# A change to a kernel

A Trainium2 kernel in Tile. Each change is traced through the code before it is run; then its result is given, and at the end why.

## The inputs

From the reference program:

~~~python
D_MODEL = 2048
BATCH = 1
SEQ = 256
DEPTH = 1
N_HEADS = 16
QK_NOPE_DIM = 128
ROPE_DIM = 64
V_HEAD_DIM = 128
Q_LORA_RANK = 512
KV_LORA_RANK = 512
MLA_WIDTH = N_HEADS * V_HEAD_DIM
CONV_WIDTH = D_MODEL
CONV_K = 3
ROPE_THETA = 10000.0
RMS_EPS = 1e-6
BLOCK_Q = 128
IN_SPLIT = [
    Q_LORA_RANK,
    KV_LORA_RANK,
    ROPE_DIM,
    MLA_WIDTH,
    CONV_WIDTH,
    CONV_WIDTH,
    CONV_WIDTH,
    CONV_WIDTH,
    D_MODEL,
    D_MODEL,
]
IN_TOTAL = sum(IN_SPLIT)
kernel_name = "hybrid_mla_shortconv_gated_merge"
_drawn_inputs = setup_inputs
def setup_inputs(seed: int = 0) -> dict:
    key = jax.random.key(seed)
    ks = jax.random.split(key, 16)
    f32 = jnp.float32
    def w(k, shape, fan_in):
        return jax.random.normal(k, shape, f32) * (fan_in ** -0.5)
    def gain(k, n):
        return 1.0 + 0.02 * jax.random.normal(k, (n,), f32)
    x = jax.random.normal(ks[0], (BATCH, SEQ, D_MODEL), f32)
    start = jax.random.randint(ks[1], (BATCH, 1), 0, 1024, dtype=jnp.int32)
    positions = start + jnp.arange(SEQ, dtype=jnp.int32)[None, :]
    return {
        "x": x,
        "positions": positions,
        "pre_norm_g": gain(ks[2], D_MODEL),
        "w_in": w(ks[3], (D_MODEL, IN_TOTAL), D_MODEL),
        "q_a_norm_g": gain(ks[4], Q_LORA_RANK),
        "w_q_b": w(ks[5], (Q_LORA_RANK, N_HEADS * (QK_NOPE_DIM + ROPE_DIM)), Q_LORA_RANK),
        "kv_a_norm_g": gain(ks[6], KV_LORA_RANK),
        "w_kv_b": w(ks[7], (KV_LORA_RANK, N_HEADS * (QK_NOPE_DIM + V_HEAD_DIM)), KV_LORA_RANK),
        "conv_w": w(ks[8], (CONV_K, CONV_WIDTH), CONV_K),
        "w_o_mla": w(ks[9], (MLA_WIDTH, D_MODEL), MLA_WIDTH),
        "w_o_conv": w(ks[10], (CONV_WIDTH, D_MODEL), CONV_WIDTH),
        "w_out": w(ks[11], (D_MODEL, D_MODEL), D_MODEL),
        "post_norm_g": gain(ks[12], D_MODEL),
    }
def setup_inputs(seed=0):
    import zlib
    import numpy as np
    out = dict(_drawn_inputs(seed))
    spreads = {}
    factors = {'q_a_norm_g': 8.0, 'kv_a_norm_g': 8.0, 'post_norm_g': 4.103}
    for name, (base, spread) in spreads.items():
        noise = np.random.default_rng([zlib.crc32(name.encode()), seed]).standard_normal(out[name].shape)
        drawn = base * np.exp(spread * noise) if base else spread * noise
        out[name] = __import__('jax').numpy.asarray(drawn.astype(out[name].dtype))
    for name, factor in factors.items():
        out[name] = (out[name] * factor).astype(out[name].dtype)
    return out
~~~

## The kernel

This version passes the check below. Parts that the changes do not touch are left out, as marked.

~~~python
import math
from contextlib import ExitStack
import numpy as np
import concourse.bass as bass
import concourse.tile as tile
from concourse import mybir
from concourse._compat import with_exitstack
from concourse.masks import make_causal_mask, make_identity
F32 = mybir.dt.float32
F32R = mybir.dt.float32r
I32 = mybir.dt.int32
AF = mybir.ActivationFunctionType
ALU = mybir.AluOpType
PSUM = bass.MemoryType.PSUM
P = 128
S = 256
NT = S // P
D = 2048
KD = D // P
H = 16
DN = 128
DR = 64
DV = 128
R = 512
KR = R // P
HG = 2
NG = H // HG
HV = 4
NV = H // HV
EPS = 1e-6
SCALE = 1.0 / math.sqrt(DN + DR)
MASKED = -3e38
UNIT = 2048
LINE = 32
HALF = UNIT // 2
SQ = S // 4
XW = S + R
PAIRS = KD // 2
FAST = (0, 3, 5, 7)
PV = {}
# ... lines 41 to 47 left out
PV_N = _at
def _two_pi():
    from fractions import Fraction
    return Fraction("6.28318530717958647692528676655900576839433879875021164195")
def _parts_exact(bits, n):
    from fractions import Fraction
    x = _two_pi()
    out = []
    for _ in range(n):
        e = math.frexp(float(x))[1]
        q = Fraction(2) ** (e - bits)
        c = (x / q).__floor__() * q
        out.append(float(c))
        x -= c
    return out
FINE = _parts_exact(9, 7)
COARSE = _parts_exact(16, 3)
_terms = [(2.0**29 * c, 0, c) for c in FINE] + [(2.0**14 * c, 1, c) for c in FINE]
TERMS = [(w, c) for m, w, c in sorted(_terms, reverse=True) if m > 2.0**-29]
@with_exitstack
def tile_layer(ctx: ExitStack, tc: tile.TileContext, xw, w0, xb, x, pos, pvec, post_g, wc, wz, wcv, wkr, wqk, wqr, wv, cwr, wd, wp, wo, out):
    nc = tc.nc
    def matmul(*a, **kw):
        return tc.keep_in_program_order(nc.tensor.matmul(*a, **kw))
    const = ctx.enter_context(tc.tile_pool(name="const", bufs=1))
    top = ctx.enter_context(tc.tile_pool(name="top", bufs=1, side="right"))
    ssq = top.tile([P, NT, LINE // 2], F32, name="ssq")
    part = top.tile([P, LINE], F32, name="part")[:, :NT]
    row_s = [top.tile([P, LINE], F32, name=f"fss{t}")[:, :1] for t in range(NT)]
    row_r = [top.tile([P, LINE], F32, name=f"frr{t}")[:, :1] for t in range(NT)]
    ident = top.tile([P, P], F32, name="ident")
    top.tile([P, 184 - P], F32, name="top_pad")
    wpool = ctx.enter_context(tc.tile_pool(name="wpool", bufs=1))
    psum = ctx.enter_context(tc.tile_pool(name="psum", bufs=1, space=PSUM))
    dram = ctx.enter_context(tc.tile_pool(name="dram", bufs=1, space=bass.MemoryType.DRAM))
    plan = []
    def add(ap, width=UNIT):
        plan.append((ap, width))
        return len(plan) - 1
    u_qa = [add(xw[i - 3] if i > 2 else None, 2 * XW) for i in range(KD // 2)]
    u_ckv = [add(wc[k]) for k in range(4)]
    u_kr = add(wkr, HALF)
# ... lines 90 to 103 left out
    for i, j in order:
        if i == "z":
            u_gate[j // 4][j % 4] = add(wz[j // 4, j % 4])
        elif i in ("a", "r", "v"):
            u_grp[i, j] = add({"a": wqk, "r": wqr, "v": wv}[i][j], R if i == "r" else UNIT)
        else:
            u_head[i][j] = add(wcv[i, j])
    pair_order = {(n, c): list(range(PAIRS)) for n in range(4) for c in range(2)}
    pair_order[0, 0] = [1, 2, 4, 0, 6, 3, 5, 7]
    for b in ((1, 0), (1, 1)):
        pair_order[b] = [0, 1, 3, 2, 5, 4, 7, 6]
    pair_order[3, 0] = [0, 1, 3, 4, 2, 6, 5, 7]
    pair_order[3, 1] = [0, 1, 3, 4, 2, 6, 5, 7]
    fast = {(n, c): FAST[: {(0, 0): 2, (0, 1): 3}.get((n, c), 4)] for n in range(2) for c in range(2)}
    fast.update({(2, 0): (4, 6), (2, 1): (4, 6, 2), (3, 0): (2, 5), (3, 1): (2, 5)})
    u_d, seven = {}, set()
    for n in range(4):
        for c in range(2):
            for k in pair_order[n, c]:
                u_d[n, c, k] = add(wd[n, c, k])
                if k in fast[n, c]:
                    seven.add(u_d[n, c, k])
    out_fast = (3, 5, 7)
    u_pair, u_out = {}, {}
    out_order = [f"p{k}" for k in range(PAIRS)] + [f"c{k}" for k in range(4)]
    for kind, k in out_order:
        k = int(k)
        if kind == "p":
            u_pair[k] = add(wp[k])
        else:
            u_out[2, k] = add(wo[0, k])
    seven.update(u_pair[k] for k in out_fast)
    u_out.update({(3, kk): add(wo[1, kk]) for kk in range(4)})
    raws, splits, early = {}, {}, {}
    pinned = {"on": False}
    between_halves = {}
    done = {"raw": 0, "split": 0}
    def load_raw(i):
        ap, w = plan[i]
        t = early.get(i)
        if t is None:
            t = wpool.tile([P, UNIT], F32, name=f"raw{i}", tag="raw", bufs=3)
        if i == 0:
            pieces = [(S, XW, w0), (XW, 2 * XW, xb[0])]
        elif i in (1, 2):
            pieces = [(j * XW, (j + 1) * XW, xb[2 * i - 1 + j]) for j in range(2)]
        else:
            pieces = [(0, w, ap)]
        for a, b, piece in pieces:
            nc.sync.dma_start(out=t[:, a:b], in_=piece)
        raws[i] = t
        if i == u_qa[5]:
            tc.keep_in_program_order(nc.sync.dma_start(out=tables_pi, in_=pos))
        if i == u_ckv[1]:
            tc.keep_in_program_order(nc.sync.dma_start(out=x_tok, in_=x))
    def split_unit(i):
        t, w = raws.pop(i), plan[i][1]
        parts, close = [], None
        if i == u_kr:
            t = t[:, :w].rearrange("p (k c) -> p k c", k=KD)
            for h in range(2):
                both = wpool.tile([P, HALF], F32R, name=f"whi{i}_{h}", tag="whi", bufs=5)
                both = both[:, :].rearrange("p (k j c) -> p k j c", k=KD // 2, j=2)
                ks = slice(h * KD // 2, (h + 1) * KD // 2)
                split_act(both[:, :, 0], both[:, :, 1], t[:, ks])
                parts.append(both.rearrange("p k j c -> p k (j c)"))
            splits[i] = parts
            return
        if i <= u_qa[-1]:
            hi, lo = (wpool.tile([P, HALF], F32R, name=f"{o}{i}", tag=o, bufs=5) for o in ("whi", "wlo"))
            for j in range(2):
                k, o = 2 * i + j, j * XW
                src = x_first if k == 0 else t[:, o : o + S]
                split_scaled(x_both, src, k)
                split_act(hi[:, j * R : (j + 1) * R], lo[:, j * R : (j + 1) * R], t[:, o + S : o + XW], True)
            splits[i] = [(hi, lo)]
            return
        if i in seven:
            splits[i] = split_seven(i, t)
            return
        for h in range(0, w, HALF):
            n = min(HALF, w - h)
            if u_out[3, 0] <= i < u_out[3, 3]:
                pool = op if i == u_out[3, 2] else op_w
                hi, lo = (pool.tile([P, HALF], F32R, name=f"w{o}{i}_{h}") for o in ("hi", "lo"))
            else:
                hi = wpool.tile([P, HALF], F32R, name=f"whi{i}_{h}", tag="whi", bufs=5)
                lo = wpool.tile([P, HALF], F32R, name=f"wlo{i}_{h}", tag="wlo", bufs=5)
            split_act(hi[:, :n], lo[:, :n], t[:, h : h + n], i == u_head[0][1], i in (u_grp["r", 0], u_grp["v", 0], u_head[0][0]))
            parts.append((hi, lo))
            if not h and i in between_halves:
                close = between_halves.pop(i)()
        if close is not None:
            close()
        splits[i] = parts
    def split_seven(i, t):
        hi, lo = (wpool.tile([P, HALF], F32R, name=f"{o}{i}", tag=o, bufs=5) for o in ("whi", "wlo"))
        hi2, lo2 = part_hi(f"ph{i}"), part_lo(f"pl{i}")
        ta, tb = (sums(f"ts{i}_{j}") for j in range(2))
        ha, hb = (sums_hi(f"th{i}_{j}") for j in range(2))
        la, lb = (sums_lo(f"tl{i}_{j}") for j in range(2))
        plus = lambda o, a, b: in_order(nc.vector.tensor_tensor(o, a, b, op=ALU.add))
        two = lambda a: a.rearrange("p (j c) -> p j c", j=2)
        def blocks():
            split_act(hi[:, :], lo[:, :], t[:, :HALF])
            split_act(hi2[:, :], lo2[:, :], t[:, HALF : 3 * R])
        if pinned["on"]:
            blocks()
        plus(two(ta[:, :]), two(t[:, :HALF]), t[:, 3 * R :].unsqueeze(1).to_broadcast([P, 2, R]))
        plus(tb[:, :R], ta[:, :R], t[:, R:HALF])
        plus(tb[:, R:], tb[:, :R], t[:, HALF : 3 * R])
        if not pinned["on"]:
            blocks()
        split_act(ha[:, :], la[:, :], ta[:, :])
        split_act(hb[:, :], lb[:, :], tb[:, :])
        f = lambda a: (a[:, :R], a[:, R:])
        (b11, b22), (t1, t3), (t2, t4) = (list(zip(f(h), f(l))) for h, l in ((hi, lo), (ha, la), (hb, lb)))
        return {"b11": b11, "b22": b22, "b21": (hi2[:, :], lo2[:, :]), "t1": t1, "t2": t2, "t3": t3, "t4": t4}
    def ahead(i, raw=3, split=1):
        while done["raw"] < min(i + raw, len(plan)):
            load_raw(done["raw"])
            done["raw"] += 1
        while done["split"] < min(i + 1 + split, len(plan)):
            while done["raw"] <= done["split"]:
                load_raw(done["raw"])
                done["raw"] += 1
            split_unit(done["split"])
            done["split"] += 1
    def take(i):
        ahead(i)
        parts = splits.pop(i)
        if i in seven:
            return parts
        def piece(j, n):
            o = j * n
            h, o = o // HALF, o % HALF
            return parts[h][0][:, o : o + n], parts[h][1][:, o : o + n]
        return piece
    def bank(name, tag="mm", bufs=4):
        return psum.tile([P, 512], F32, name=name, tag=tag, bufs=bufs)
    def product(ps, a, b, first, last):
        (ah, al), (bh, bl) = a, b
        matmul(ps, ah, bh, start=first, stop=False)
        matmul(ps, ah, bl, start=False, stop=False)
        matmul(ps, al, bh, start=False, stop=last)
    def first_parts(blocks):
        for ps, w, both, first, _ in blocks:
            matmul(ps[:, :], w[0], both, start=first, stop=False)
    def second_parts(blocks):
        for ps, w, both, _, last in blocks:
            matmul(ps[:, :S], w[1], both[:, :S], start=False, stop=last)
    def in_order(i):
        return tc.keep_in_program_order(i) if pinned["on"] else i
    def split_act(hi, lo, src, keep=False, later=False):
        a = nc.scalar.activation(hi, src, AF.Copy)
        b = nc.vector.tensor_tensor(lo, src, hi.bitcast(F32), op=ALU.subtract)
        if keep or pinned["on"]:
            tc.keep_in_program_order(a)
        if keep or later or pinned["on"]:
            tc.keep_in_program_order(b)
    pv = const.tile([P, -(-PV_N // LINE) * LINE + S], F32, name="pv")
    nc.scalar.dma_start(out=pv[:, :], in_=pvec)
    x_first = pv[:, -(-PV_N // LINE) * LINE :]
    def col(name, k=0):
        o, _ = PV[name]
        return pv[:, o + k : o + k + 1]
    mhalf = const.tile([P, 1], F32, name="mhalf")
    nc.gpsimd.memset(mhalf[:, :], -0.5)
    hpi = const.tile([P, 1], F32, name="hpi")
    nc.gpsimd.memset(hpi[:, :], math.pi / 2)
    warm = const.tile([P, 1], F32, name="warm")
    nc.scalar.activation(warm[:, :], mhalf[:, :], AF.Sigmoid)
    idle = bank("idle", tag="st", bufs=1)
    one = nc.const_aps.tensor(1.0, [P, P], F32)
    for _ in range(8):
        matmul(idle[:, :P], one, one, start=True, stop=True)
    const.tile([P, LINE - 8 + 112], F32, name="const_pad")
    low = const.tile([P, HALF], F32, name="low", tag="low", bufs=1)
    cos_t, sin_t, r_x = (low[:, i * S : (i + 1) * S] for i in range(3))
    r_both = const.tile([P, LINE], F32, name="r_both")
    nc.gpsimd.memset(r_both[:, :], 0.0)
    r_col, r_sq = r_both[:, :NT], r_both[:, NT : 2 * NT]
    main = ctx.enter_context(ExitStack())
    hp = main.enter_context(tc.tile_pool(name="hp", bufs=1))
    x_both = hp.tile([P, KD, 2 * S], F32R, name="x_both")
    mix = {k: hp.tile([P, 2, 4 * P], F32R, name=f"mix{k}") for k in FAST[:2]}
    qa_parts = [hp.tile([P, 2, 2 * S], F32R, name=f"qa{i}", tag=f"qa{i}", bufs=1) for i in range(2)]
    cstack, astack = (main.enter_context(ExitStack()) for _ in range(2))
    cv_pool = cstack.enter_context(tc.tile_pool(name="cv_pool", bufs=1, side="right"))
    cv_f = cv_pool.tile([P, KD, S], F32, name="cv_f")
    at_pool = astack.enter_context(tc.tile_pool(name="at_pool", bufs=1, side="right"))
    at_f = at_pool.tile([P, H, S], F32, name="at_f")
    lstack, bstack = (main.enter_context(ExitStack()) for _ in range(2))
    lp = lstack.enter_context(tc.tile_pool(name="lp", bufs=1, side="right"))
    bp = bstack.enter_context(tc.tile_pool(name="bp", bufs=1, side="right"))
    ckv_both = bp.tile([P, KR, 2 * S], F32R, name="ckv")
    def qa(k):
        return qa_parts[k // 2][:, k % 2]
    def ckv(k):
        return ckv_both[:, k]
    kr = bp.tile([P, 2, S], F32R, name="kr")
    mask = bp.tile([P, 3 * P], F32, name="mask")
    nc.gpsimd.memset(mask[:, :], 0.0)
    for o in (0, 2 * P):
        make_causal_mask(nc, mask[:, o : o + P], mask_val=MASKED)
    lat_f = {n: at_f[:, 4 * i : 4 * i + 4, :].rearrange("p (t k) s -> p t (k s)", t=NT) for i, n in enumerate(("qa", "ckv"))}
# ... lines 310 to 314 left out
    def temp(name, shape=(P, S), dt=F32, bufs=2, tag=None):
        tag, n = tag or name.rstrip("0123456789_"), shape[-1]
        if n % LINE == 0:
            return (lp if tag in ("cw", "mv1x", "mv2x") else bp).tile(list(shape), dt, name=name, tag=tag, bufs=bufs)
        return bp.tile([P, -(-n // LINE) * LINE], dt, name=name, tag=tag, bufs=bufs)[:, :n]
    def turned(src, via, n, far=None, queue=nc.gpsimd):
# ... lines 321 to 323 left out
        if far is None:
            far = dram.tile([P, P * n], F32, name="far", tag=f"far{n}", bufs=4)[:, :]
        def go():
            f = far.rearrange("(q y) (i m) -> i y q m", q=4, i=4)
            for i in range(4):
                m = via[32 * i : 32 * i + 32, :].rearrange("y (q m) -> y q m", q=4)
                tc.keep_in_program_order(queue.dma_start(out=f[i], in_=m))
        def come(dst):
            tc.keep_in_program_order(queue.dma_start(out=dst, in_=far))
        return go, come
    def by_rows(t, n):
        return t.rearrange("p (i k x) -> p k i x", i=4, k=n)
    def quarters(t):
        return t.rearrange("p k (i x) -> p k i x", i=4)
    def split_scaled(dst, src, k):
        if k < 2:
            a = nc.vector.tensor_scalar(dst[:, k, :S], src, col("pre_g", k), None, op0=ALU.mult)
        else:
            a = nc.scalar.activation(dst[:, k, :S], src, AF.Copy, scale=col("pre_g", k))
        tc.keep_in_program_order(a)
        tc.keep_in_program_order(
            nc.vector.scalar_tensor_tensor(
                dst[:, k, S:], src, col("pre_g", k), dst[:, k, :S].bitcast(F32), op0=ALU.mult, op1=ALU.subtract
            )
        )
    def squares(name, chunks):
        ss = temp(f"ss_{name}", (P, NT), tag="rms_s")
        for t, (src, junk) in enumerate(chunks):
            a = nc.scalar.activation(junk, src, AF.Square, accum_out=ss[:, t : t + 1])
            if name == "x":
                tc.keep_in_program_order(a)
        return ss
    def inverse_root(r, v):
        tc.keep_in_program_order(
            nc.gpsimd.tensor_tensor(r, v, mhalf[:, :].to_broadcast([P, NT]), op=ALU.pow)
        )
    def input_norm():
# ... lines 361 to 368 left out
        far = dram.tile([NT, S // NT], F32, name="far_r")
# ... lines 370 to 377 left out
    def whole(dst, ps):
        t = temp("half")
        nc.scalar.activation(t[:, :], ps[:, S:], AF.Copy)
        nc.vector.tensor_tensor(dst, ps[:, :S], t[:, :], op=ALU.add)
    def rows(dst):
        tc.keep_in_program_order(nc.vector.tensor_tensor(dst, dst, r_x[:, :], op=ALU.mult))
    tables_pi = temp("ta_i", (P, SQ), I32, 1)
    def tables():
        pi = tables_pi
        y, n1, n2, r = (temp(f"ta_{n}", (P, SQ), bufs=1) for n in "ymnr")
        def scale(*a, **kw):
            tc.keep_in_program_order(nc.gpsimd.tensor_scalar(*a, **kw))
        def minus(*a):
            tc.keep_in_program_order(nc.gpsimd.tensor_tensor(*a, op=ALU.subtract))
        tc.keep_in_program_order(nc.gpsimd.tensor_copy(y[:, :], pi[:, :]))
        scale(r[:, :], y[:, :], col("freq"), None, op0=ALU.mult)
        def less(r, n, c):
            scale(y[:, :], n[:, :], c, None, op0=ALU.mult)
            minus(r[:, :], r[:, :], y[:, :])
        inv = 1.0 / (2.0 * math.pi)
        big, small = 1.5 * 2.0**38, 1.5 * 2.0**23
        scale(y[:, :], r[:, :], inv, None, op0=ALU.mult)
        scale(n1[:, :], y[:, :], big, big, op0=ALU.add, op1=ALU.subtract)
        minus(n2[:, :], y[:, :], n1[:, :])
# ... lines 402 to 404 left out
        scale(n1[:, :], r[:, :], inv, small, op0=ALU.mult, op1=ALU.add)
        scale(n1[:, :], n1[:, :], small, None, op0=ALU.subtract)
        for c in COARSE:
            less(r, n1, c)
# ... lines 409 to 421 left out
        tc.keep_in_program_order(
            nc.vector.tensor_scalar(sin_t[:, :], sin_t[:, :], col("sign"), None, op0=ALU.mult)
        )
        yield
    def rope(src, dst, keep=False):
        a, b = temp("rp_a", bufs=1), temp("rp_b", bufs=1)
        first = nc.vector.tensor_tensor(a[:, :], src, cos_t[:, :], op=ALU.mult)
        if keep:
            tc.keep_in_program_order(first)
        for q in range(4):
            i, o = slice(32 * q, 32 * q + 32), slice(32 * (q ^ 1), 32 * (q ^ 1) + 32)
            nc.vector.tensor_tensor(b[o, :], src[i, :], sin_t[i, :], op=ALU.mult)
        nc.vector.tensor_tensor(dst, a[:, :], b[:, :], op=ALU.add)
    def latent_products(pss, k, w, wk):
        cols = [x_both[:, k, o : o + P] for o in (0, P, S, S + P)]
        wh, wl_ = w(wk, R)
        for i, ws, first, last in ((0, wh, True, False), (2, wh, False, False), (0, wl_, False, True)):
            for t in range(NT):
                matmul(
                    pss[t][:, :], cols[i + t], ws, start=first and k == 0, stop=last and k == KD - 1
                )
    def latent_norm(name, pss, then=None):
# ... lines 444 to 446 left out
        nc.vector.scalar_tensor_tensor(v[:, :], ss[:, :], 1.0 / R, r_sq[:, :], op0=ALU.mult, op1=ALU.mult)
        nc.vector.tensor_scalar(v[:, :], v[:, :], EPS, None, op0=ALU.add)
        inverse_root(r[:, :], v[:, :])
        if then:
            then()
        nc.vector.tensor_tensor(r[:, :], r[:, :], r_col[:, :], op=ALU.mult)
        far = dram.tile([P, NT * R], F32, name=f"far_{name}")
# ... lines 454 to 460 left out
    def latent_split(name, both, g):
        f = lat_f[name].rearrange("p t (i k x) -> p k t i x", i=4, k=KR)
        for k in range(KR):
            hi, lo = (both(k)[:, o : o + S].rearrange("p (t i x) -> p t i x", t=NT, i=4) for o in (0, S))
            tc.keep_in_program_order(nc.scalar.activation(hi, f[:, k], AF.Copy, scale=col(g, k)))
            tc.keep_in_program_order(
                nc.vector.scalar_tensor_tensor(lo, f[:, k], col(g, k), hi.bitcast(F32), op0=ALU.mult, op1=ALU.subtract)
            )
# ... lines 469 to 488 left out
    ahead(u_kr)
    w = splits.pop(u_kr)
    ps = bank("kr")
    for k in range(KD):
# ... lines 493 to 499 left out
    def key_rope():
        rows(kr_f)
        rope(kr_f, kr_f, True)
        split_act(kr[:, 0, :], kr[:, 1, :], kr_f)
    def pair(name, shape, bufs=1):
        return [temp(f"{name}_{n}", shape, F32R, bufs, tag=f"{name}_{n}") for n in ("hi", "lo")]
# ... lines 506 to 513 left out
        def rest():
            second_parts(blocks)
            for ps in pss:
                f = temp("f")
                whole(f[:, :], ps)
                yield f
        return rest
    def group_a(g, together=False):
        w = take(u_grp["a", g])
        q = narrow([f"qn{g}_{j}" for j in range(HG)], w, 0, qa)
        keys = lambda: narrow([f"kn{g}_{j}" for j in range(HG)], w, HG, ckv)
        k = keys() if together else None
        yield
        qn, kn = pair("qn", (P, HG, S)), temp("kn", (P, 2, HG, S), F32R, 1)
# ... lines 528 to 536 left out
    def group_r(g):
        kw = {} if g else {"tag": "cv", "bufs": 2}
        rest = narrow([f"qr{g}"], take(u_grp["r", g]), 0, qa, **kw)
        yield
        qr = temp("qr", (P, HG, S), F32R)
        (f,) = rest()
        rope(f[:, :], f[:, :])
        for j in range(HG):
            own, other = (slice(DR * i, DR * i + DR) for i in (j, 1 - j))
            split_act(qr[own, j, :], qr[other, j, :], f[own, :], g == 0)
        groups["r", g] = qr
    def group_v(v):
        vv = pair("vv", (P, NT, HV * DV))
        w = take(u_grp["v", v])
        for t in range(NT):
            ps = bank(f"vv{v}_{t}")
            for k in range(KR):
                c = [ckv(k)[:, o + t * P : o + (t + 1) * P] for o in (0, S)]
                product(ps[:, :], c, w(k, HV * DV), k == 0, k == KR - 1)
            split_act(vv[0][:, t, :], vv[1][:, t, :], ps[:, :], v == 0)
        groups["v", v] = vv
        yield
    def mixed(dst, blocks, raw):
        mix_raw(blocks, raw)
        split_act(dst[:, 0, :], dst[:, 1, :], raw)
    def mix_raw(blocks, raw):
        (a11, a21), (a12, a22) = blocks
        m7, m5, m6, m3 = (
            raw[:, j * P : (j + 1) * P].rearrange("p (i x) -> p i x", i=a11.shape[1]) if len(a11.shape) == 3 else raw[:, j * P : (j + 1) * P]
            for j in range(4)
        )
        minus = lambda o, a, b: in_order(nc.vector.tensor_tensor(o, a, b, op=ALU.subtract))
        minus(m7, a21, a11)
        minus(m5, a21, a22)
        minus(m6, a11, m5)
        minus(m3, a12, m6)
    def mixed_x(dst, k, rows, raw):
        xs = [rows(j) for j in range(2)]
        for j, x in enumerate(xs):
            h, l = (x_both[:, 2 * k + j, o : o + S].bitcast(F32) for o in (0, S))
            nc.vector.tensor_tensor(x, h, l, op=ALU.add)
        mixed(dst, [[x[:, t * P : (t + 1) * P] for t in range(NT)] for x in xs], raw)
    def make(i, j, *more):
        return {"a": group_a, "r": group_r, "v": group_v}[i](j, *more)
    def finish_all(*steps):
        for g in steps:
            for _ in g:
                pass
    def scores(h):
# ... lines 586 to 590 left out
        o = sc[:, :S].rearrange("p (i k) -> p i k", i=2)
        mm(o, qn[0][:, j, t0], kn[:, :, j, :P], start=True, stop=False)
        mm(sc[:, :P], qn[1][:, j, t0], kn[:, 0, j, :P], start=False, stop=False)
        mm(o, qr[:, j, t0], kr[:, :, :P], start=False, stop=True)
        o = sc[:, S:]
        product(o, [a[:, j, t1] for a in qn], [kn[:, i, j, :] for i in range(2)], True, False)
        for i in range(2):
            mm(o, qr[:, j, t1], kr[:, i, :], start=False, stop=i == 1)
        return lambda behind: softmax(h, sc, behind)
    def softmax(h, sc, behind):
# ... lines 601 to 612 left out
        for t in range(NT):
            o = slice(t * P, (2 * t + 1) * P)
            nc.vector.reduce_max(mx[:, t : t + 1], p[:, o], axis=mybir.AxisListType.X)
        nc.vector.tensor_scalar(nb[:, :], mx[:, :], -SCALE, None, op0=ALU.mult)
        for t in range(NT):
            o = slice(t * P, (2 * t + 1) * P)
# ... lines 619 to 623 left out
        for t in range(NT):
            o = slice(t * P, (2 * t + 1) * P)
            nc.vector.tensor_scalar(p[:, o], p[:, o], rs[:, t : t + 1], None, op0=ALU.mult)
        go, come = turned(p[:, :], temp("via", (P, 3 * P), bufs=1), 3)
        go()
        return p, lambda: come(p[:, :])
    def turn(p):
        pt = temp("pt", (P, 2, 3 * P), F32R, 1)
        hi, lo = (pt[:, j : j + 1, :].rearrange("p o (k q) -> p (o k) q", k=3) for j in range(2))
        split_act(quarters(hi), quarters(lo), by_rows(p[:, :], 3), True)
        return pt
    def values(h, pt):
# ... lines 636 to 640 left out
        mm = matmul
        mm(both, vv[0][:, 0, vs], pt[:, :, :S], start=True, stop=False)
        yield
        mm(o[:, :S], vv[1][:, 0, vs], pt[:, 0, :S], start=False, stop=False)
        mm(o[:, P:S], vv[1][:, 1, vs], pt[:, 0, S:], start=False, stop=False)
        mm(both[:, :, P:], vv[0][:, 1, vs], pt[:, :, S:], start=False, stop=True)
        at = at_t[:, h // HV, :, :].rearrange("p t (i k x) -> p t i k x", i=4, k=HV)[:, :, :, j, :]
        f = temp("f")
# ... lines 649 to 652 left out
    def quarter(pss, w, i):
        for t in range(NT):
            for k4 in range(4):
                k = 4 * i + k4
                a = [x_both[:, k, o + t * P : o + (t + 1) * P] for o in (0, S)]
                product(pss[t][:, :], a, w(k4, 512), k == 0, k == KD - 1)
    def gates(v, i):
        if i == 0:
            z_ps["now"] = [bank(f"z{v}_{t}") for t in range(NT)]
        quarter(z_ps["now"], take(u_gate[v][i]), i)
    def gates_done(v):
        for t in range(NT):
            ps, g, r = z_ps["now"][t], at_t[:, v, t, :], r_col[:, t : t + 1]
            nc.scalar.activation(g, ps[:, :], AF.Sigmoid, scale=r)
            now = nc.vector.scalar_tensor_tensor(g, ps[:, :], r, g, op0=ALU.mult, op1=ALU.mult)
            if v == 0:
                tc.keep_in_program_order(now)
    def gates_turn(v, t):
        g = at_t[:, v, t, :]
        go, come = turned(g, temp("cw", (P, 512), bufs=2), 4)
        go()
        return lambda: come(g)
    cv_t = cv_f[:, :, :].rearrange("p (j t k) s -> p j t (k s)", j=4, t=NT)
    cv_ps = {}
    def channels(h, i):
        if i == 0:
            cv_ps["now"] = [bank(f"cv{h}_{t}", tag="cv", bufs=2) for t in range(NT)]
        quarter(cv_ps["now"], take(u_head[h][i]), i)
        if i == 3:
            channels_done(*divmod(h, 4))
    def channels_done(j, n):
        for t in range(NT):
            ps, r = cv_ps["now"][t], r_col[:, t : t + 1]
            w, u = cv_w[:, t, :], cv_t[:, j, t, :]
            if n == 0:
                nc.scalar.activation(u, ps[:, :], AF.Copy, scale=r)
            elif n == 1:
                nc.vector.scalar_tensor_tensor(u, ps[:, :], r, u, op0=ALU.mult, op1=ALU.mult)
            elif n == 2:
                nc.scalar.activation(w, ps[:, :], AF.Copy, scale=r)
            else:
# ... lines 694 to 697 left out
    def channels_join(j, t):
        u, w = cv_t[:, j, t, :], cv_w[:, t, :]
        nc.vector.tensor_tensor(u, u, w, op=ALU.mult)
        via = temp("cw", (P, 512), bufs=2) if t else temp("mv2", (P, 512), bufs=1, tag="mv2x")
        go, come = turned(u, via, 4)
        go()
        return lambda: come(u)
    def taps(j, t):
        u, parts = cv_t[:, j, t, :], []
        def bring(dst, src):
            tc.keep_in_program_order(nc.gpsimd.dma_start(out=dst, in_=src))
# ... lines 709 to 716 left out
        def tap(d):
            cw = temp("cw", (P, 512), bufs=2)
            bring(cw[:, :], cwr[2 - d : 3 - d, 512 * j : 512 * (j + 1)].to_broadcast([P, 512]))
            return cw
        def join(dst, a, b, op):
            tc.keep_in_program_order(nc.vector.tensor_tensor(dst, a, b, op=op))
# ... lines 723 to 732 left out
    cv_w = bp.tile([P, NT, 512], F32, name="cv_w")
    tap, coming, ps_by_head = None, [], {}
    def arrive():
        coming.pop(0)()
    def score(h, later=False):
        made_here = scores(h)
        def rest():
            ps_by_head[h], come = made_here(later)
            coming.append(come)
        return rest if later else rest()
    for h in range(H):
        v, at = divmod(h, HV)
        if at == 0:
            for i in range(4):
                gates(v, i)
                if v == 0 and i == 0:
                    ckv_come()
                elif v == 0 and i == 1:
                    next(table_parts)
                    key_rope()
                elif v == 0 and i == 2:
                    latent_split("qa", qa, "q_g")
                elif v and i == 0:
                    arrive()
                elif v and i == 1:
                    pt = turn(ps_by_head.pop(h - 1))
                    next(tap)
                elif v and i == 2:
                    o = values(h - 1, pt)
                    next(o)
# ... lines 763 to 779 left out
        if h == 0:
            score(h)
        if at in (1, 3) and h < H - 1:
            arrive()
        if at == 0:
# ... lines 785 to 789 left out
        else:
            pt = turn(ps_by_head.pop(h - 1))
        if h == H - 2:
            score(h + 1)
        if h == 3 * HV + 1:
            mix[FAST[2]] = const.tile([P, 2, 4 * P], F32R, name=f"mix{FAST[2]}", tag="low", bufs=1)
        if v and at == 1:
            k = FAST[v - 1]
            mixed_x(mix[k], k, lambda j: temp("f")[:, :], temp("cw", (P, 512), bufs=2)[:, :])
        if h == H - 2:
            k = FAST[3]
            mix[k] = hp.tile([P, 2, 4 * P], F32R, name=f"mix{k}", tag="qa0", bufs=1)
# ... lines 802 to 810 left out
        for g in steps:
            next(g)
        if not at:
            arrive()
            if v:
                coming.append(channels_join(v - 1, 0))
        ahead_by_one = at in (0, 2) and h < H - 2
        if ahead_by_one:
            rest = score(h + 1, later=True)
        finish_all(*steps[::-1])
        if h == H - 1:
            pt = turn(ps_by_head.pop(h))
        channels(h, 3)
        if ahead_by_one:
            rest()
        if at == 2 or h == H - 1:
            next(tap)
        while len(coming) > ahead_by_one and h < H - 1:
            arrive()
        if h == H - 1:
# ... lines 831 to 833 left out
        if at == 1:
            tap = taps(v, 1)
            next(tap)
        elif at == 3 and h + 1 < H or h == H - 2:
            tap = taps(v, 0)
            next(tap)
    coming.append(channels_join(3, 0))
    while coming:
        arrive()
    bstack.close()
    spool = ctx.enter_context(ExitStack())
    sp = spool.enter_context(tc.tile_pool(name="sp", bufs=1))
    def ring(tag, dt, size=HALF, bufs=2):
        return lambda name: sp.tile([P, size], dt, name=name, tag=tag, bufs=bufs)
    sums, sums_hi, sums_lo = (ring(tag, dt) for tag, dt in (("ts", F32), ("th", F32R), ("tl", F32R)))
    for r in (sums, sums_hi):
        r("home")
    gate = [[None] * NT for _ in range(2)]
    def gate_tile(n, t):
        gate[n][t] = sp.tile([P, D], F32, name=f"g{n}_{t}")
# ... lines 854 to 859 left out
    def at_place(k):
        return x_both, k
    cv_first, cv_stack = {}, main.enter_context(ExitStack())
    def cv_place(k):
        return (cv_first["area"], k) if k < 8 else (x_both, k - 8)
    def m_place(k):
        return x_both, (k + 8) % KD
    def part_of(place):
        def part(k, t):
            area, k = place(k)
            return tuple(area[:, k, o + t * P : o + (t + 1) * P] for o in (0, S))
        return part
    x_part, cv_part, m_part = part_of(at_place), part_of(cv_place), part_of(m_place)
    def split_turned(src, place, c, t):
        area, k = place(4 * c)
        hi, lo = (area[:, k : k + 4, o + t * P : o + (t + 1) * P] for o in (0, S))
        split_act(quarters(hi), quarters(lo), by_rows(src, 4), True)
    def split_group(place, src, c):
        for t in range(NT):
            split_turned(src[:, c, t, :], place, c, t)
    def mixed_turned(dst, src, k, later=False):
        c, k = divmod(k, 2)
        rows = [by_rows(src(c, t), 4) for t in range(NT)]
        raw = const.tile([P, HALF], F32, name=f"xm{c}{k}", tag="low", bufs=1)[:, : 4 * P]
        mix_raw([[x[:, 2 * k + j] for x in rows] for j in range(2)], raw)
        close = lambda: split_act(dst[:, 0, :], dst[:, 1, :], raw)
        return close if later else close()
    def columns(c, j):
        return slice((2 * c + j) * R, (2 * c + j + 1) * R)
    def block(n, c, part, mix, between, outs=None):
        small = [("st", 1), ("o", 1), ("cv", 2), ("cv", 2)]
        homes = {False: [("mm", 4)] * 4, True: small}
        sums_at = n < 2 or c == 1
        q = {}
        for at, names in ((not sums_at, ("p2", "q3", "q4", "d22")), (sums_at, ("p1", "q5", "q7", "q6"))):
            for name, (tag, bufs) in zip(names, homes[at]):
                q[name] = bank(f"{name}_{n}{c}", tag=tag, bufs=bufs)
# ... lines 897 to 900 left out
            if k in quick:
                for name, a, b in (
                    ("p1", part(2 * k, 0), "b11"), ("q5", mix_part(k, 1), "t1"), ("q7", mix_part(k, 0), "t3"),
                    ("q6", mix_part(k, 2), "t2"), ("p2", part(2 * k + 1, 0), "b21"), ("q3", mix_part(k, 3), "b22"),
                    ("q4", part(2 * k + 1, 1), "t4"),
                ):
                    calls.append((k, name, a, b))
            else:
                for name, t, j in (("p2", 0, 0), ("q3", 0, 1), ("q4", 1, 0), ("d22", 1, 1)):
                    for i in range(2):
                        calls.append((k, name, part(2 * k + i, t), {(0, 0): 0, (1, 1): 1, (1, 0): 2, (0, 1): 3}[i, j]))
        firsts, lasts = {}, {}
        for at, (k, name, a, b) in enumerate(calls):
            firsts.setdefault(name, at)
            lasts[name] = at
        tt = lambda o, a, b, op=ALU.add: nc.vector.tensor_tensor(o, a, b, op=op)
        def first_sums(outs):
            ev = hp.tile([P, 2 * R], F32, name=f"ev_{n}{c}", tag="qa1", bufs=1)
            t_a, t_b = ev[:, :R], ev[:, R:]
            if outs is None:
                more = const.tile([P, HALF], F32, name=f"more_{n}{c}", tag="low", bufs=1)
                outs = [[t_a, t_b], [more[:, :R], more[:, R:]]]
            (o11, o12), (o21, o22) = outs
            nc.scalar.activation(t_a, q["p1"][:, :], AF.Copy)
            tt(t_b, q["q6"][:, :], t_a, ALU.subtract)
            tt(o21, q["q7"][:, :], t_b)
            tt(o12, q["q5"][:, :], t_b)
            tt(o22, q["q5"][:, :], o21)
            return outs, t_a
        at = 0
        for i, k in enumerate(order):
            w = take(u_d[n, c, k])
            if i == max(order.index(f) for f in quick) + 1:
                outs, t_a = first_sums(outs)
                (o11, o12), (o21, o22) = outs
            between(i)
            while at < len(calls) and calls[at][0] == k:
                _, name, a, b = calls[at]
                product(q[name][:, :], a, w[b] if k in quick else w(b, R), firsts[name] == at, lasts[name] == at)
                at += 1
        ends = {
            (0, 0): lambda: tt(o11, q["p2"][:, :], t_a),
            (1, 0): lambda: tt(o21, q["q4"][:, :], o21, ALU.subtract),
            (0, 1): lambda: tt(o12, q["q3"][:, :], o12),
            (1, 1): lambda: tt(o22, q["d22"][:, :], o22),
        }
        if n == 3:
            return outs, ends
        for end in ends.values():
            end()
        return outs
    def features(c):
        for t in range(NT):
            split_turned(gate[0][t][:, c * R : (c + 1) * R], m_place, c, t)
    make_identity(nc, ident[:, :])
    for n in range(2):
        if n:
            lstack.close()
            last_gate = spool.enter_context(tc.tile_pool(name="last_gate", bufs=1))
            gate[1][1] = last_gate.tile([P, D], F32, name="g1_1")
        for c in range(2):
            def between(i):
                if n == c == 1 and i in (2, 4, 6):
                    split_group(at_place, at_t, i // 2 - 1)
            outs = [[gate[n][t][:, columns(c, j)] for j in range(2)] for t in range(NT)]
            block(n, c, x_part, mix, between, outs)
            for t in range(NT):
                for o in outs[t]:
                    nc.scalar.activation(o, o, AF.Sigmoid, scale=r_col[:, t : t + 1])
    later = []
    def gated():
        if later:
            g, o = later.pop(0)
            nc.vector.tensor_tensor(g, o, g, op=ALU.mult)
    def between(c, i):
        gated()
        if c == 0 and i in (1, 2):
            if i == 1:
                split_group(at_place, at_t, 3)
            for k in fast[2, 1][2 * i - 2 : 2 * i]:
                mixed_turned(mix_at[k], lambda c, t: at_t[:, c, t, :], k)
        elif (c, i) == (0, 3):
            astack.close()
            cv_first["area"] = cv_stack.enter_context(tc.tile_pool(name="cv_first", bufs=1, side="right")).tile(
                [P, KD // 2, 2 * S], F32R, name="cv_first"
            )
        if (c, i) in ((0, 4), (0, 6), (1, 3), (1, 5)):
            split_group(cv_place, cv_t, {(0, 4): 0, (0, 6): 1, (1, 3): 2, (1, 5): 3}[c, i])
    quarters_of = [(t, j) for t in range(NT) for j in range(2)]
    mix_at = dict(zip(fast[2, 1], (mix[k] for k in FAST[:2])))
    mix_at[fast[2, 1][2]] = hp.tile([P, 2, 4 * P], F32R, name="mix_at", tag="qa0", bufs=1)
    for c in range(2):
        q = block(2, c, x_part, mix_at, lambda i: between(c, i))
        later += [(gate[0][t][:, columns(c, j)], q[t][j]) for t in (1, 0) for j in range(2)]
    def between(c, i):
        gated()
        if c == 0 and i in (2, 3):
            mixed_turned(mix_cv[fast[3, 0][i - 2]], lambda c, t: cv_t[:, c, t, :], fast[3, 0][i - 2])
        elif c and i in (4, 5):
            features(i - 4)
        elif c and i == 6:
            mix_of(out_fast[0])
    mix_cv = dict(zip(fast[3, 0], (mix[k] for k in FAST)))
    mix_m = dict(zip(out_fast, [hp.tile([P, 2, 4 * P], F32R, name="mix_m", tag="qa0", bufs=1)] + [mix[k] for k in FAST]))
    def mix_of(k):
        return mixed_turned(mix_m[k], lambda c, t: gate[0][t][:, c * R : (c + 1) * R], k, k != out_fast[0])
    for c in range(2):
        q, finals = block(3, c, cv_part, mix_cv, lambda i: between(c, i))
        pinned["on"] = c == 1
        for j in range(2):
            steps = []
            for t in range(NT):
                if c and j:
                    ahead(u_pair[t])
                m, y = (gate[i][t][:, columns(c, j)] for i in range(2))
                in_order(finals[t, j]())
                in_order(nc.vector.tensor_tensor(y, q[t][j], y, op=ALU.mult))
                in_order(nc.vector.tensor_tensor(m, m, y, op=ALU.add))
                steps.append((turned(m, y, 4), m))
                steps[-1][0][0]()
            for (_, come), m in steps:
                come(m)
    cv_stack.close()
    cstack.close()
    ends = ctx.enter_context(tc.tile_pool(name="ends", bufs=1, side="right"))
    xr = ends.tile([P, NT, D], F32, name="xr")
    gb = ends.tile([P, D], F32, name="gb")
    ends_in = {
        ("p", 6): (gb[:, :], post_g.to_broadcast([P, D])),
        ("c", 2): (xr[:, 0], x[:, 0]),
        ("c", 3): (xr[:, 1], x[:, 1]),
    }
    def out_product(ps, t, w, kk, ks=range(4)):
        for k4 in ks:
            k = 4 * kk + k4
            product(ps[:, :], m_part(k, t), w(k4, 512), k == 0, k == KD - 1)
    pair_banks = {
        tj: bank(f"pair{tj[0]}{tj[1]}", tag=tag, bufs=2 if tag == "cv" else 1)
        for tj, tag in zip(quarters_of, ("st", "o", "cv", "cv"))
    }
    block_of = {(0, 0): 0, (1, 1): 1, (1, 0): 2, (0, 1): 3}
    def pair_products(k, w):
        by_half = sorted(((t, j, i) for t, j in pair_banks for i in range(2)), key=lambda b: (k > 0 and block_of[b[2], b[1]] > 1))
        for n, (t, j, i) in enumerate(by_half):
            stop = (t, j) == (1, 1) and k == PAIRS - 2 and all(b[:2] != (1, 1) for b in by_half[n + 1 :])
            product(pair_banks[t, j][:, :], m_part(2 * k + i, t), w(block_of[i, j], R), k == i == 0, stop)
    sum_banks = {}
    def pair_by_seven(k, w):
        if not sum_banks:
            sum_banks.update({name: bank(f"{name}_out") for name in ("p1", "q6", "q5", "q7")})
        part = lambda j: tuple(mix_m[k][:, o, j * P : (j + 1) * P] for o in range(2))
        first, last = k == out_fast[0], k == out_fast[-1]
        product(sum_banks["p1"][:, :], m_part(2 * k, 0), w["b11"], first, last)
        product(pair_banks[0, 0][:, :], m_part(2 * k + 1, 0), w["b21"], False, last)
        product(pair_banks[0, 1][:, :], part(3), w["b22"], False, last)
        for name, a, b in (("q5", part(1), "t1"), ("q7", part(0), "t3"), ("q6", part(2), "t2")):
            product(sum_banks[name][:, :], a, w[b], first, last)
        product(pair_banks[1, 0][:, :], m_part(2 * k + 1, 1), w["t4"], False, last)
    tt = lambda o, a, b, op=ALU.add: nc.vector.tensor_tensor(o, a, b, op=op)
    def out_block(c, t, ps):
        cs = slice(512 * c, 512 * c + 512)
        junk = op.tile([P, 512], F32, name=f"junk{c}_{t}", tag="junk", bufs=2)
        in_order(nc.scalar.activation(junk[:, :], ps[:, :], AF.Square, accum_out=ssq[:, t, c : c + 1]))
        if c == 3 and t:
            return ps
        og_now = nc.vector.tensor_tensor(og[:, t, cs], ps[:, :], gb[:, cs], op=ALU.mult)
        if c == 3 or pinned["on"]:
            tc.keep_in_program_order(og_now)
    for kind, k in out_order:
        k = int(k)
        if (kind, k) in ends_in:
            dst, src = ends_in[kind, k]
            tc.keep_in_program_order(nc.scalar.dma_start(out=dst, in_=src))
        if (kind, k) == ("c", 3):
            spool.close()
            op_w = ctx.enter_context(tc.tile_pool(name="op_w", bufs=1, side="right"))
            op = ctx.enter_context(tc.tile_pool(name="op", bufs=1))
            og = op.tile([P, NT, D], F32, name="og")
        if kind == "p":
            if k in (3, 5):
                features((k + 1) // 2)
                between_halves[u_pair[k + 1]] = lambda k=k: mix_of(k + 2)
            w = take(u_pair[k])
            (pair_by_seven if k in out_fast else pair_products)(k, w)
            continue
        if k == 0:
            ev = hp.tile([P, HALF], F32, name="ev_out", tag="qa1", bufs=1)
            more = const.tile([P, HALF], F32, name="more_out", tag="low", bufs=1)
            pair_out = dict(zip(quarters_of, (e[:, o : o + R] for e in (ev, more) for o in (0, R))))
            t_a, t_b, o21, o22 = pair_out.values()
            in_order(nc.scalar.activation(t_a, sum_banks["p1"][:, :], AF.Copy))
            in_order(tt(t_b, sum_banks["q6"][:, :], t_a, ALU.subtract))
        w = take(u_out[2, k])
        if k == 0:
            in_order(tt(o21, sum_banks["q7"][:, :], t_b))
            in_order(tt(t_b, sum_banks["q5"][:, :], t_b))
            in_order(tt(o22, sum_banks["q5"][:, :], o21))
            third_ps = [bank(f"out2_{t}") for t in range(NT)]
        elif k == 1:
            for tj, o in pair_out.items():
                in_order(tt(o, pair_banks[tj][:, :], o, ALU.subtract if tj == (1, 0) else ALU.add))
        elif k == 3:
            for (t, c), o in pair_out.items():
                out_block(c, t, o)
            pinned["on"] = False
        for ks in ((0, 1), (2, 3)):
            for t in range(NT):
                out_product(third_ps[t], t, w, k, ks)
    last = []
    def row_norm(t):
        ss, rr = row_s[t], row_r[t]
        nc.scalar.activation(ss[:, :], ssq[:, t, 3:4], AF.Sqrt, scale=1.0 / D, bias=part[:, t : t + 1])
        tc.keep_in_program_order(nc.vector.reciprocal(rr[:, :], ss[:, :]))
        return rr
    def normed(t, a, b, rr):
        cs = slice(a, b)
        r = nc.vector.scalar_tensor_tensor(
            og[:, t, cs], og[:, t, cs], rr[:, 0:1], xr[:, t, cs], op0=ALU.mult, op1=ALU.add
        )
        tc.keep_in_program_order(r)
    def store(t, a, b, src):
        tc.keep_in_program_order(nc.sync.dma_start(out=out[t * P : (t + 1) * P, a:b], in_=src))
    def finish(t):
        rr = row_norm(t)
        for a, b in ((0, 256), (256, 512), (512, 1024), (1024, 1536), (1536, 2048)):
            normed(t, a, b, rr)
            store(t, a, b, og[:, t, a:b])
    def finish_by_two(t, ps):
        fins = [bank(f"fin{i}", tag=tag, bufs=2 if tag == "cv" else 1)[:, :S] for i, tag in enumerate(("st", "o", "cv"))]
        cuts = [(512 + S * i, 512 + S * (i + 1)) for i in range(3)]
        for fin, (a, b) in zip(fins, cuts):
            matmul(fin, ident[:, :], xr[:, t, a:b], start=True, stop=False)
        def weighted(a, b):
            r = nc.vector.tensor_tensor(og[:, t, 1536 + a : 1536 + b], ps[:, a:b], gb[:, 1536 + a : 1536 + b], op=ALU.mult)
            tc.keep_in_program_order(r)
        weighted(0, 256)
        rr = row_norm(t)
        dg = op.tile([P, P], F32, name="dg")
        tc.keep_in_program_order(nc.scalar.activation(dg[:, :], ident[:, :], AF.Copy, scale=rr[:, 0:1]))
        o = op.tile([P, 768], F32, name="o_fin")
        for i, (fin, (a, b)) in enumerate(zip(fins, cuts)):
            matmul(fin, dg[:, :], og[:, t, a:b], start=False, stop=True)
            tc.keep_in_program_order(nc.scalar.activation(o[:, S * i : S * (i + 1)], fin, AF.Copy))
        normed(t, 0, 512, rr)
        store(t, 0, 512, og[:, t, :512])
        normed(t, 1280, 1536, rr)
        weighted(256, 512)
        store(t, 512, 1024, o[:, :512])
        normed(t, 1536, 2048, rr)
        store(t, 1280, 2048, og[:, t, 1280:])
        store(t, 1024, 1280, o[:, 512:])
    for t in range(NT):
        out_block(2, t, third_ps[t])
    nc.vector.reduce_sum(part[:, :], ssq[:, :, :3], axis=mybir.AxisListType.X)
    nc.vector.tensor_scalar(part[:, :], part[:, :], 1.0 / D, EPS, op0=ALU.mult, op1=ALU.add)
    pss = [bank(f"out3_{t}") for t in range(NT)]
    for t in range(NT):
        for kk in range(4):
            if t == 0:
                last.append(take(u_out[3, kk]))
            if t == 0 and kk < 2:
                for ks in ((0, 1), (2, 3)):
                    for u in range(NT):
                        out_product(pss[u], u, last[kk], kk, ks)
            elif kk > 1:
                out_product(pss[t], t, last[kk], kk)
        ps = out_block(3, t, pss[t])
        finish_by_two(t, ps) if t else finish(t)
def _cols(w):
    k, n = w.shape
    return np.ascontiguousarray(
        w.reshape(k // P, P, n // P, P).transpose(2, 1, 0, 3)
    ).reshape(n // P, P, k)
def _feat(v):
    return v.reshape(-1, P).T
def kernel(x, positions, pre_norm_g, w_in, q_a_norm_g, w_q_b, kv_a_norm_g, w_kv_b,
           conv_w, w_o_mla, w_o_conv, w_out, post_norm_g):
    import concourse.bacc as bacc
    from concourse.bass_utils import run_bass_kernel_spmd
    arr = lambda a: np.asarray(a)
    x, w_in, w_q_b, w_kv_b = arr(x), arr(w_in), arr(w_q_b), arr(w_kv_b)
    conv_w, w_o_mla, w_o_conv, w_out = arr(conv_w), arr(w_o_mla), arr(w_o_conv), arr(w_out)
# ... lines 1183 to 1190 left out
    def grouped(w):
        w = _cols(np.ascontiguousarray(w).reshape(R, -1)).reshape(NG, -1, P, R)
        return np.ascontiguousarray(w.transpose(0, 2, 1, 3)).reshape(NG, P, -1)
# ... lines 1194 to 1196 left out
    def in_pairs(w):
        q = w.reshape(PAIRS, 2, P, 2, 2, R).transpose(3, 0, 2, 1, 4, 5)
        return np.stack([q[..., i, j, :] for i, j in ((0, 0), (1, 1), (1, 0), (0, 1))], axis=-2).reshape(2, PAIRS, P, UNIT)
    freq = (10000.0 ** (-np.arange(0, DR, 2) / DR)).astype(np.float32)
    pv = np.zeros((P, PV_N), np.float32)
    cols = {
        "pre_g": _feat(arr(pre_norm_g)), "q_g": _feat(arr(q_a_norm_g)), "kv_g": _feat(arr(kv_a_norm_g)),
        "freq": np.tile(freq, 4)[:, None],
        "sign": np.repeat(np.array([1, -1, 1, -1], np.float32), 32)[:, None],
    }
    for name, (o, n) in PV.items():
# ... lines 1208 to 1235 left out
    for name, a in arrays.items():
        ins[f"{name}_dram"] = a
        args.append(
            nc.dram_tensor(f"{name}_dram", a.shape, mybir.dt.from_np(a.dtype), kind="ExternalInput").ap()
        )
    args.append(nc.dram_tensor("out_dram", (S, D), F32, kind="ExternalOutput").ap())
    with tile.TileContext(nc, schedule_with_timeline_sim=True) as tc:
        tile_layer(tc, *args)
    r = run_bass_kernel_spmd(nc, [ins], core_ids=[0])
    return r.results[0]["out_dram"].reshape(1, S, D)
~~~

## The check

Each version is built for the chip and then run in the instruction-level simulator with its race detector on. The run must end, and the outputs must be finite and agree with the reference within bounds. A version can fail by a data race, a semaphore race, a deadlock, NaN or inf, wrong values, a read of memory that it has not written, or a refusal by the build. The simulator fills memory that was never written with NaN and refuses most reads of bytes that still belong to an earlier tile. Tile gives a tile its slot at its first write; tiles of one tag take their slots in the order in which the code first writes them, while other ready work may be reordered; a deadlock over slots is found when the kernel is built.

## Change 1, to the kernel above

~~~diff
--- before.py
+++ after.py
@@ -998,12 +998,11 @@
             mixed_turned(mix_cv[fast[3, 0][i - 2]], lambda c, t: cv_t[:, c, t, :], fast[3, 0][i - 2])
         elif c and i in (4, 5):
             features(i - 4)
-        elif c and i == 6:
-            mix_of(out_fast[0])
     mix_cv = dict(zip(fast[3, 0], (mix[k] for k in FAST)))
     mix_m = dict(zip(out_fast, [hp.tile([P, 2, 4 * P], F32R, name="mix_m", tag="qa0", bufs=1)] + [mix[k] for k in FAST]))
     def mix_of(k):
-        return mixed_turned(mix_m[k], lambda c, t: gate[0][t][:, c * R : (c + 1) * R], k, k != out_fast[0])
+        return mixed_turned(mix_m[k], lambda c, t: gate[0][t][:, c * R : (c + 1) * R], k, True)
+    between_halves.update({u_pair[k - 1]: lambda k=k: mix_of(k) for k in out_fast})
     for c in range(2):
         q, finals = block(3, c, cv_part, mix_cv, lambda i: between(c, i))
         pinned["on"] = c == 1
@@ -1079,7 +1078,6 @@
         if kind == "p":
             if k in (3, 5):
                 features((k + 1) // 2)
-                between_halves[u_pair[k + 1]] = lambda k=k: mix_of(k + 2)
             w = take(u_pair[k])
             (pair_by_seven if k in out_fast else pair_products)(k, w)
             continue
~~~

### Trace

1. The hunks in order.
   - Hunk 1a drops the call `mix_of(out_fast[0])` at `(c, i) == (1, 6)` of the last `block(3, 1)`. That call wrote a raw tile of const tag `low` (bufs=1) and `mix_m[3]` (hp tag `qa0`).
   - Hunk 1b makes `mix_of` always return the deferred `close`.
   - Hunk 1c registers `between_halves` for `u_pair[2]`, `u_pair[4]`, `u_pair[6]` with `mix_of(3)`, `mix_of(5)`, `mix_of(7)`, before the `block(3, c)` loop.
   - Hunk 2 drops the registration inside the `k in (3, 5)` branch.

2. Are the keys legal for the hook? It sits in the ordinary path of `split_unit`, after `if i in seven: ... return`. `seven` holds `u_pair[3]`, `u_pair[5]`, `u_pair[7]`, so units 2, 4 and 6 reach `if not h and i in between_halves`. Each closure binds `k=k`, and `close()` runs after the second half. That matches a deferred return.

3. Do the hooks for 5 and 7 move? `ahead(i)` splits while `done["split"] < i + 2`, so unit i+1 is split inside `take(i)`. `u_pair[4]` is split in `take(u_pair[3])`, after `features(2)`. `u_pair[6]` is split in `take(u_pair[5])`, after `features(3)`. These are the points at which the old registration fired, so the two calls stay put.

4. When does the hook for `u_pair[2]` fire? The plan ends with `u_d`, then p0..p7 consecutively.
   - The last `take(u_d[3, 1, 7])` splits up to `u_pair[0]`.
   - In the loop after `block(3, 1)`, at c=1, j=1, `if c and j: ahead(u_pair[t])` runs.
   - For t=0 it splits up to `u_pair[1]`; for t=1 it splits up to `u_pair[2]`.
   
   So `mix_of(3)` is emitted at c=1, j=1, t=1, before `in_order(finals[t, j]())` of that trip, not at `take(u_pair[1])`.

5. Is its source data present? `divmod(3, 2)` gives c=1, k=1, so `gate[0][t][:, R:2R]` is read. That is `columns(0, 1)`, written and brought back by `come(m)` in the c=0 pass. The values are ready. The destination `mix_m[3]` in `qa0` follows `mix_at`, last read in `block(2, 1)`; that slot is free.

6. What holds the `low` slot at that moment? `block(3, 1)` is called without `outs`, so `first_sums` makes `more = const.tile([P, HALF], ..., tag="low", bufs=1)` and returns `outs = [[t_a, t_b], [more[:, :R], more[:, R:]]]`. With order [0, 1, 3, 4, 2, 6, 5, 7] and quick (2, 5), the largest index is 6, so `first_sums` runs at i=7. Before the change, `mix_of(3)` at i=6 made `xm11` and split it at once, ahead of `more_31`. Now `xm11` comes after `more_31` in the tag.

7. Is `more_31` finished when `xm11` is first written? `o22` is `more[:, R:]`, which is `q[1][1]`. Its remaining accesses are at t=1, j=1: `(1, 1): lambda: tt(o22, q["d22"][:, :], o22)` through `finals[1, 1]()`, then `tensor_tensor(y, q[t][j], y, op=ALU.mult)`. Both are emitted after `ahead(u_pair[1])`. `more_31` cannot be released until both are done, and the tag has one slot.

8. Can the scheduler run those accesses first and save it? `pinned["on"] = c == 1` is true for this loop. In `mix_raw`, `minus` is wrapped as `in_order(nc.vector.tensor_tensor(...))`, hence kept in program order. `minus(m7, a21, a11)` is the first write of `xm11`. The later `in_order(finals[1, 1]())` and the multiply by `q[1][1]` are Vector instructions pinned in the same way. So `minus(m7)` waits for the slot of `more_31`; its release waits for `finals[1, 1]` and the multiply; those are pinned behind `minus(m7)`. The cycle closes with no data-dependent escape.

9. Could anything loosen it? The other `low` users (`more_out`, the later `xm` tiles) come afterwards, and no second buffer is given. The part of `block` left out builds `calls`, not these tiles. The pinned second-half `split_act` of `u_pair[2]` also follows `minus` and adds nothing that frees the slot.

10. Weighing. Hooks 5 and 7 and the sources are sound. The moved `mix_of(3)` asks for the single `low` slot while `more_31` still has later accesses, with program order pinned on both sides. This happens on every schedule and is met while the kernel is built, before any value could be wrong. The forecast is a slot deadlock found by the build.

Verdict before the run: it deadlocks (chance of passing: 3 in 100).

### Result

The version deadlocked.

~~~text
DeadlockException: Deadlock detected!
Tile raw182_8486 (needed by I-8487, InstDMACopy from kernel.py::153) is waiting for a slot of tag 'raw' of pool 'wpool' (bufs=3); all of that tag's slots are held by raw179_8329, raw180_8348, raw181_8435.
Tile xm11_8354 (needed by I-8355, InstTensorTensor from kernel.py::568) is waiting for a slot of tag 'low' of pool 'const' (bufs=1); all of that tag's slots are held by more_31_8279.
If the tiles on a line above must be live at the same time, raise bufs= for their tag or give some of them another tag.
  line 1240, in kernel: with tile.TileContext(nc, schedule_with_timeline_sim=True) as tc:
~~~

## Trying a fix

Steps 7 and 8 found this fault: `xm11_8354` waits for the single `low` slot that `more_31_8279` holds. The `raw182_8486` line likely follows from it. A repair must emit `u_pair[2]`'s split after `finals[1, 1]` and its multiply; calling `ahead` there with `split=0` keeps the hook.

~~~diff
--- before.py
+++ after.py
@@ -1011,5 +1011,5 @@
             for t in range(NT):
                 if c and j:
-                    ahead(u_pair[t])
+                    ahead(u_pair[t], split=1 - t)
                 m, y = (gate[i][t][:, columns(c, j)] for i in range(2))
                 in_order(finals[t, j]())
~~~

At t=1 only raws are fetched, up to `u_pair[3]`; with units 0 and 1 split, that leaves two live raws in three slots. `take(u_pair[1])` then splits `u_pair[2]`, so `xm11` follows every access of `more_31`. The new risk is the sixth `whi` half against five slots, but it waits only for `u_pair[0]`'s products, already emitted. `mix_m[3]` is still written before its use at `u_pair[3]`. A hidden second fault seems unlikely. Chance of passing: 88 in 100.

The patched version passed the check.

The pass confirms that `u_pair[2]` split in `take(u_pair[1])`, after the last accesses of `more_31`, closes no cycle over `low`, and that the `raw` wait goes with it. The patched version was not run on a chip. The patch cures the fault and keeps all three hooks. It moves `u_pair[2]`'s split past the loop's last sums and past `u_pair[0]`'s products; the hooks for 5 and 7 fire later and need no mending.

Two sentences of the try need correcting. The sixth `whi` half is no new risk: without the patch `ahead(u_pair[1])` already asks for it, before `u_pair[0]`'s products are emitted, and the patch puts the request after them. The word "must" is too strong as well: only the hook's first write of `xm11` has to follow the last accesses of `more_31`, and keeping `mix_of(3)` at i=6, as the first kernel does, also avoids this cycle, though it gives up the moved hook.

## Why change 1 failed

The deciding rule comes from the code and the message: with one slot in a tag, the next tile's first write must not precede, in pinned program order, an access on which the present holder's release depends. Before the change, `mix_of(out_fast[0])` ran at i=6, so its raw tile was read and released before `first_sums` made its tile at i=7.

On a chip. The build stops while the instructions are being ordered, so no program exists and nothing reaches a chip.

The trace in hindsight. Steps 4, 6, 7 and 8 decided it; the message and the pass bear out the cycle, and the loop count (t=1, unit `u_pair[2]`) recounts correctly.

Step 4 is false in "The plan ends with `u_d`, then p0..p7": eight `u_out` units follow. Step 9 is false in "The other `low` users ... come afterwards": `low`, `mix5` and earlier `more` and `xm` tiles take that tag before. Neither touches the cycle.

Step 6 rests on `quick` being (2, 5), whose definition is left out, and step 9 guesses what the unseen lines of `block` build; the message bears out that `more_31` precedes `xm11`. The trace did not foresee the blocked `raw` tag. No second fault showed in the patched version.

To carry over. When a step that first-writes a tile of a bufs=1 tag moves to a prefetch hook, find which `ahead` call actually fires it, and check that every remaining access to the tag's present holder is emitted before it wherever both are kept in program order.
